# A change to a kernel

A Trainium2 kernel in raw Bass. Each change is traced through the code before it is run; then its result is given, and at the end why.

## The inputs

From the reference program:

~~~python
D_MODEL = 1024
BATCH = 1
SEQ = 2048
DEPTH = 1
N_META = 16
RWKV_WIDTH = D_MODEL // 2
HEAD_DIM = 64
RWKV_HEADS = RWKV_WIDTH // HEAD_DIM
W_LORA = 64
A_LORA = 64
G_LORA = 128
RWKV_PROJ = 3 * RWKV_WIDTH + W_LORA + A_LORA + G_LORA
RWKV_SPLITS = [RWKV_WIDTH, 2 * RWKV_WIDTH, 3 * RWKV_WIDTH, 3 * RWKV_WIDTH + W_LORA, 3 * RWKV_WIDTH + W_LORA + A_LORA]
GN_EPS = 64e-5
S5_WIDTH = D_MODEL // 2
S5_GROUP = 16
S5_GROUPS = S5_WIDTH // S5_GROUP
S5_STATE = 64
N_BRANCH = 2
PROJ_WIDTH = RWKV_PROJ + S5_WIDTH + N_BRANCH * D_MODEL
D_FF = 2816
CONV_W = 3
RMS_EPS = 1e-6
kernel_name = "rwkv7_s5_gated_hybrid_block"
~~~

The reference program's inputs, by name, type and shape:

~~~text
x: float32 [1, 2048, 1024]
meta_tokens: float32 [16, 1024]
norm_mix_pre: float32 [1, 1024]
norm_mix_post: float32 [1, 1024]
w_in: float32 [1, 1024, 4352]
rwkv_shift_mu: float32 [1, 1792]
rwkv_w0: float32 [1, 512]
rwkv_w_up: float32 [1, 64, 512]
rwkv_a0: float32 [1, 512]
rwkv_a_up: float32 [1, 64, 512]
rwkv_g_up: float32 [1, 128, 512]
rwkv_k_k: float32 [1, 512]
rwkv_k_a: float32 [1, 512]
rwkv_r_k: float32 [1, 8, 64]
rwkv_ln_gain: float32 [1, 512]
rwkv_ln_bias: float32 [1, 512]
rwkv_w_branch: float32 [1, 512, 1024]
s5_lambda_re: float32 [1, 32, 64]
s5_lambda_im: float32 [1, 32, 64]
s5_log_dt: float32 [1, 32]
s5_b_re: float32 [1, 32, 64, 16]
s5_b_im: float32 [1, 32, 64, 16]
s5_c_re: float32 [1, 32, 16, 64]
s5_c_im: float32 [1, 32, 16, 64]
s5_d: float32 [1, 512]
s5_w_glu: float32 [1, 512, 2048]
w_out: float32 [1, 1024, 1024]
norm_ffn_pre: float32 [1, 1024]
norm_ffn_post: float32 [1, 1024]
ffn_w_up: float32 [1, 1024, 5632]
ffn_conv_w: float32 [1, 3, 2816]
ffn_conv_b: float32 [1, 2816]
ffn_w_down: float32 [1, 2816, 1024]
~~~

## The kernel

This version passes the check below. Parts that the changes do not touch are left out, as marked.

~~~python
import math
from contextlib import ExitStack
import concourse.bass as bass
from concourse import mybir
F32 = mybir.dt.float32
F32R = mybir.dt.float32r
BF16 = mybir.dt.bfloat16
ALU = mybir.AluOpType
ACT = mybir.ActivationFunctionType
P = 128
D_MODEL, SEQ, N_META = 1024, 2048, 16
T = N_META + SEQ
KD = D_MODEL // P
SLOTS = 2
RMS_EPS, GN_EPS = 1e-6, 64e-5
RWKV_WIDTH, HEAD_DIM = D_MODEL // 2, 64
PAIRS = RWKV_WIDTH // P
# ... lines 18 to 35 left out
N_TOK = T // N_BLOCKS
COLUMNS = (("mu", M_RWKV), ("w0", PAIRS), ("a0", PAIRS), ("k_k", PAIRS), ("k_a", PAIRS), ("r_k", PAIRS), ("ln_g", PAIRS),
           ("ln_b", PAIRS), ("ffn_pre", KD), ("conv_w", CONV_W * M_FF), ("conv_b", M_FF))
COL = {name: sum(n for _, n in COLUMNS[:j]) for j, (name, _) in enumerate(COLUMNS)}
# ... lines 40 to 52 left out
    rows_loaded, gain_loaded, squares_done, std_ready, rstd_ready, unit_ready, turned, hi_ready, lo_ready, eps_ready = sems(
        name, [("rows_loaded", ROWS), "gain_loaded", "squares_done", "std_ready", "rstd_ready", "unit_ready", "turned",
               "hi_ready", "lo_ready", "eps_ready"])
    with ExitStack() as ctx:
        sb = lambda n, shape, dt: ctx.enter_context(nc.sbuf_tensor(f"{name}_{n}", shape, dt))
# ... lines 58 to 60 left out
        squares = sb("squares", [P, D_MODEL], BF16)
        stat = sb("stat", [P, ROWS, 3], F32)
        eps = sb("eps", [P, 1], F32)
        block = ctx.enter_context(nc.Block())
# ... lines 65 to 68 left out
        def _(sp):
            for t, at, n in TILES:
                if t >= ROWS:
                    sp.wait_ge(unit_ready, t - ROWS + 1)
                sp.dma_start(rows[0:n, t % ROWS, :], src[at:at + n, :]).then_inc(rows_loaded[t % ROWS], 16)
                if t == 0:
                    sp.dma_start(gains[:], gain_rows).then_inc(gain_loaded, 16)
# ... lines 76 to 119 left out
        def _(pe):
            for t, at, n in TILES:
                pe.wait_ge(unit_ready, t + 1)
                if t >= TURNS:
                    pe.wait_ge(lo_ready, t - TURNS + 1)
                for k in range(KD):
                    mm = nc.tensor.transpose(turned_ps(t, n)[:, k, :], unit[0:n, t % UNITS, k * P:(k + 1) * P], ident[0:n, 0:n])
                mm.then_inc(turned, 1)
# ... lines 128 to 133 left out
def in_projection(nc, name, sems, psum, x_hi, x_lo, w_tiles, mu, s5_small, s5_bc, s5_tab, s5_u, s5_y, rwkv_out, gate_out, ident):
# ... lines 135 to 145 left out
    G, H, C, N = S5_GROUPS, S5_GROUP, S5_CHUNK, S5_CHUNKS
# ... lines 147 to 151 left out
    with ExitStack() as ctx:
        sb = lambda n, shape, dt=F32: ctx.enter_context(nc.sbuf_tensor(f"{name}_{n}", shape, dt))
# ... lines 154 to 190 left out
        block = ctx.enter_context(nc.Block())
# ... lines 192 to 418 left out
        def _(dve):
# ... lines 420 to 537 left out
            def tables(k):
                gs = bass.ds(2 * k, TWO)
                mult, sub, add = ALU.mult, ALU.subtract, ALU.add
# ... lines 541 to 618 left out
            def tile(m, i, v, kind):
# ... lines 620 to 626 left out
                if kind == "rwkv":
# ... lines 628 to 633 left out
                    V.scalar_tensor_tensor(mixed[:, v, :], mixed[:, v, :], mu[:, bass.ds(r, 1)], pre[:, 2:2 + T],
                                           ALU.mult, ALU.add).then_inc(mixed_ready, 1)
# ... lines 636 to 644 left out
            tile_loop(dve, tile, scan_begins)
def rwkv_prepare(nc, name, sems, psum, proj, lora, cols, prep, bonus_out, gate_out, chunk_decay):
    (loaded, lora_loaded, lora_ready, constants_ready, zeroed, ones_ready,
# ... lines 648 to 664 stand in the diff
    WIDE = SPAN[0]
    with ExitStack() as ctx:
        sb = lambda n, shape, dt=F32: ctx.enter_context(nc.sbuf_tensor(f"{name}_{n}", shape, dt))
        ups = sb("ups", [P, 2, RWKV_WIDTH])
# ... lines 669 to 677 stand in the diff
        one_less = sb("one_less", [P, PAIRS])
        block = ctx.enter_context(nc.Block())
        col = lambda key, j: cols[:, COL[key] + j:COL[key] + j + 1]
# ... lines 681 to 685 left out
        blocks = lambda t: t.rearrange("p (n c) -> p n c", n=BLOCKS)
        ORDER = ("w", "a", "g", "bonus", "norm")
        banks_of = lambda which, s, n: banks((ORDER.index(which) + s) % 2, n)
        @block.sync
        def _(sp):
            tokens = lambda h: slice(START[h], START[h] + SPAN[h])
            def load(s, j, h, n):
                if s >= RKV_SLOTS:
                    sp.wait_ge(bonus_ready, s - RKV_SLOTS + 1)
                sp.dma_start(rkv[:, s % RKV_SLOTS, :, 0:n], proj[j:3 * PAIRS:PAIRS, :, tokens(h)].rearrange("a p t -> p a t")).then_inc(loaded[s % RKV_SLOTS], 16)
            sp.dma_start(ups[:], lora).then_inc(lora_loaded, 16)
            sp.dma_start(low[:], proj[3 * PAIRS:3 * PAIRS + 2].rearrange("a p t -> p a t")).then_inc(lora_loaded, 16)
# ... lines 698 to 705 stand in the diff
                sp.wait_ge(bonus_ready, s + 1)
                sp.dma_start(bonus_out[j][:, tokens(h)], bonus[:, h, 0:n]).then_inc(bonus_stored[h], 16)
                for unit in units(s + RKV_SLOTS, min(s + RKV_SLOTS + 1, UNITS)):
                    load(*unit)
            for h in range(2):
                for stored in (gate_stored, roles_stored, bonus_stored):
                    sp.wait_ge(stored[h], 16 * PAIRS)
        @block.tensor
# ... lines 714 to 751 left out
        def _(act):
# ... lines 753 to 755 left out
            def first_steps(s, j, h, n):
# ... lines 757 to 760 left out
                nc.scalar.activation(blocks(sig[:, h, 0:n]), banks_of("w", s, n), ACT.Sigmoid, bias=col("w0", j)).then_inc(sig_ready, 1)
                act.wait_ge(a_summed, s + 1)
                if s >= 2:
                    act.wait_ge(kk_a, s - 1)
                nc.scalar.activation(blocks(a[:, h, 0:n]), banks_of("a", s, n), ACT.Sigmoid, bias=col("a0", j)).then_inc(a_ready, 1)
# ... lines 766 to 775 stand in the diff
                nc.scalar.activation(work[:, h, 0:n], kk[:, h, 0:n], ACT.Square).then_inc(kk_squared, 1)
            for unit in units(0, 2):
                first_steps(*unit)
            for s, j, h, n in units():
# ... lines 780 to 783 left out
                nc.scalar.activation(sig[:, h, 0:n], cs[:, h, 0:n], ACT.Exp, scale=-DECAY).then_inc(decay_exp, 1)
                nc.scalar.activation(cs_prev[:, h, 0:n], cs_prev[:, h, 0:n], ACT.Exp, scale=-DECAY).then_inc(prev_exp, 1)
                act.wait_ge(decay_exp, s + 1)
                nc.scalar.activation(cs[:, h, 0:n], cs[:, h, 0:n], ACT.Exp, scale=DECAY).then_inc(grow_exp, 1)
# ... lines 788 to 794 left out
        def _(dve):
# ... lines 796 to 826 left out
            for s, j, h, n in units():
                r, v = rkv[:, s % RKV_SLOTS, 0, 0:n], rkv[:, s % RKV_SLOTS, 2, 0:n]
                kk_, work_, a_, bonus_ = kk[:, h, 0:n], work[:, h, 0:n], a[:, h, 0:n], bonus[:, h, 0:n]
# ... lines 830 to 839 left out
                V.tensor_tensor(role[:, h, ROLE_K, 0:n], bonus_, cs[:, h, 0:n], ALU.mult).then_inc(role_k, 1)
                dve.wait_ge(norm_inverted, s + 1)
                V.tensor_tensor(kk_, kk_, work_, ALU.mult).then_inc(kk_normed, 1)
                dve.wait_ge(kk_normed, s + 1)
                dve.wait_ge(prev_exp, s + 1)
                V.scalar_tensor_tensor(role[:, h, ROLE_A, 0:n], kk_, -1.0, cs_prev[:, h, 0:n], ALU.mult, ALU.mult).then_inc(role_a, 1)
                V.tensor_tensor(kk_, kk_, a_, ALU.mult).then_inc(kk_a, 1)
                dve.wait_ge(kk_a, s + 1)
                V.tensor_tensor(role[:, h, ROLE_B, 0:n], kk_, cs[:, h, 0:n], ALU.mult).then_inc(role_b, 1)
                for unit in units(s + 2, min(s + 3, UNITS)):
                    dve.wait_ge(role_b, s + 1)
# ... lines 851 to 873 stand in the diff
        heads_ar = sb("heads_ar", [P, 4, 2, PAIRS, 2, S])
        heads_bkv = sb("heads_bkv", [P, LANES, 3, PAIRS, 2, S])
        grams = sb("grams", [P, 4, 3, PAIRS, P])
        toks = sb("toks", [P, 4, 3, PAIRS, P])
        pairs_ar = sb("pairs_ar", [P, LANES, PAIRS, 2, S])
        l_t = sb("l_t", [P, LANES, PAIRS, P])
        x = sb("x", [P, LANES, PAIRS, P])
        q = sb("q", [P, LANES, PAIRS, P])
# ... lines 882 to 887 left out
        y_bd = sb("y_bd", [P, PAIRS, 2, HEAD_DIM])
        stat = sb("stat", [P, 4, PAIRS])
        eps = sb("eps", [P, 1])
        flat = sb("flat", [P, 2, PAIRS, LANES * S])
        post = sb("post", [P, 2, 2, PAIRS, LANES * S])
        block = ctx.enter_context(nc.Block())
        LEVELS, FIRST_LEVELS = 5, 3
        WIDE = LANES * S
# ... lines 896 to 899 left out
        MASKED = 9
        LX, XQ = (0, 2), (1, 3)
# ... lines 902 to 907 stand in the diff
            if not isinstance(c, int) or c > 0:
                eng.wait_ge(sem, per * c)
        def seen(g, lane):
            return g - 1 if lane == 0 else g
        def chunk_of(g, lane):
            return 2 * g - 1 if lane == 0 else 2 * g
        def first(c):
            return isinstance(c, int) and c == 0
        def groups(eng, step):
            step(0, 0, 0, (1,), BOTH)
            with eng.Fori(0, (GROUPS - 3) // 2) as i:
                step(2 * i + 1, 1, i, BOTH, BOTH)
                step(2 * i + 2, 0, i + 1, BOTH, BOTH)
            step(GROUPS - 2, 1, (GROUPS - 3) // 2, BOTH, BOTH)
            step(GROUPS - 1, 0, (GROUPS - 1) // 2, BOTH, ())
        @block.sync
        def _(sp):
# ... lines 925 to 931 left out
            def load_pre(g, lane):
# ... lines 933 to 936 left out
                for q, r in enumerate((ROLE_A, ROLE_R)):
                    sp.dma_start(pairs_ar[:, lane, :, q, S - n:S], prep[r][:, :, bass.ds(t0, n)].rearrange("j p t -> p j t")).then_inc(pre_loaded[lane], 16)
                for q, src in enumerate((prep[ROLE_B], prep[ROLE_K], v_dram)):
                    load(heads_bkv[:, lane, q], src, t0, n, pre_loaded[lane])
            def load_main(g, parity, lane):
                c, v = chunk_of(g, lane), slot(parity, lane)
                t0, n = tokens_of(c)
                again = not isinstance(g, int) or c >= 4
                if again:
                    sp.wait_ge(w_done, c - 3)
                load(heads_ar[:, v, 0], prep[ROLE_A], t0, n, a_loaded[v])
                if again:
                    sp.wait_ge(y_done, c - 3)
                load(heads_ar[:, v, 1], prep[ROLE_R], t0, n, r_loaded[v])
# ... lines 951 to 981 stand in the diff
            T_ = nc.tensor
            pre_role = lambda lane, r, j: heads_bkv[:, lane, {ROLE_B: 0, ROLE_K: 1, ROLE_V: 2}[r], j].rearrange("p h c -> p (h c)")
            main_role = lambda v, r, j: heads_ar[:, v, {ROLE_A: 0, ROLE_R: 1}[r], j].rearrange("p h c -> p (h c)")
            def grams_of(lane, v, k):
                at(pe, pre_loaded[lane], 128, k, 128)
# ... lines 987 to 1002 left out
            def lx(lane, v, k, l):
# ... lines 1004 to 1011 left out
            def xq(lane, v, k, l, last):
# ... lines 1013 to 1023 left out
            def turn_x(lane, v, k, l):
# ... lines 1025 to 1028 left out
            def main_w(g, parity, lane, loads, pairs):
                c, v, k = chunk_of(g, lane), slot(parity, lane), seen(g, lane)
                if pairs[0] == 0:
                    before = loads - 1 if v == slot(0, 0) else loads
                    pe.wait_ge(a_loaded[v], 32 * before + 32)
                    at(pe, toks_ready[lane], 3, k, 3)
                    at(pe, toks_ready[1], 3, seen(g, 1), 3)
                    at(pe, masked[lane], MASKED, k, MASKED)
                    at(pe, m_ready, 1, c, 1)
                    done(pe, w_ready, 1, c)
                for j in pairs:
                    T_.matmul(bank(4)[:, j, :], grams[:, v, 0, j, :], toks[:, v, V_PLACE, j, :], start=True, stop=False)
                    mm = T_.matmul(bank(4)[:, j, :], main_role(v, ROLE_A, j), m[:, (lane + 1) % 2, j, :], start=False, stop=True)
                if pairs[-1] == PAIRS - 1:
                    mm.then_inc(w_done, 1)
            def main_u(g, parity, lane):
                c, v, k = chunk_of(g, lane), slot(parity, lane), seen(g, lane)
                at(pe, x_ready[lane], LEVELS, k, LEVELS)
                at(pe, w_ready, 1, c, 1)
                done(pe, u_ready, 1, c)
                for j in range(PAIRS):
                    mm = T_.matmul(bank(5)[:, j, :], x_t[:, v, j, :], w[:, j, :], start=True, stop=True)
                mm.then_inc(u_done, 1)
            def main_m(g, parity, lane, pairs):
                c, v = chunk_of(g, lane), slot(parity, lane)
                if pairs[0] == 0:
                    at(pe, u_ready, 1, c, 1)
                    done(pe, m_half, 1, c)
                    done(pe, y_flat, 2, c)
                for j in pairs:
                    T_.matmul(bank(6)[:, j, :], toks[:, v, K_PLACE, j, :], toks[:, v, V_PLACE, j, :], start=True, stop=False)
                    mm = T_.matmul(bank(6)[:, j, :], toks[:, v, B_PLACE, j, :], u[:, j, :], start=False, stop=True)
                if pairs[-1] == PAIRS - 1:
                    mm.then_inc(m_done, 1)
# ... lines 1063 to 1075 left out
            def turn_y(c, states):
                at(pe, normed, 2, c, 2)
                pe.wait_ge(m_half, states)
                at(pe, y_flat, 2, c, 2)
                for j in range(PAIRS):
                    mm = T_.transpose(bank(6)[:, j, :], y_bd[:, j].rearrange("p h c -> p (h c)"), ident)
                mm.then_inc(y_turned, 1)
# ... lines 1083 to 1119 left out
            def step(g, parity, loads, mains, pres):
                n, o = g + 1, 1 - parity
                has_a = 0 in mains
                b = chunk_of(g, 1)
                pb = b - 2
                has_pb = not isinstance(g, int) or g >= 1
                two, four = ((0, 1), (2, 3)), (0, 1, 2, 3)
                next_loads = loads + 1 if parity == 1 else loads
                ys = lambda lane, pairs: main_y(g, parity, lane, loads, pairs)
                ws = lambda lane, pairs: main_w(g, parity, lane, loads, pairs)
                if not pres:
                    main_u(g, parity, 0)
                    main_m(g, parity, 0, four)
                    ys(0, four)
                    turn_y(pb, b)
                    ws(1, four)
                    main_u(g, parity, 1)
                    ys(1, four)
                    turn_y(b - 1, b)
                    turn_y(b, b)
                    return
                place = pre_head(n, o, pres, (lambda: main_u(g, parity, 0)) if has_a else lambda: None,
                                 (lambda: main_m(g, parity, 0, four)) if has_a else lambda: None)
# ... lines 1143 to 1174 stand in the diff
            pe.wait_ge(masks_loaded, 16)
            levels(pre_head(0, 0, (1,)), lambda l, chain: None, FIRST_LEVELS)
            for sem, n in ((lx_done, FIRST_LEVELS), (xq_done, FIRST_LEVELS), (xt_turned, FIRST_LEVELS - 1)):
                pe.wait_ge(sem[1], n)
                pe.sem_inc(sem[1], LEVELS - FIRST_LEVELS)
            groups(pe, step)
        @block.vector
# ... lines 1182 to 1206 stand in the diff
                    V.tensor_tensor(dst[rows, :, h * S:(h + 1) * S], bank(b)[rows, :, q * S:(q + 1) * S],
                                    masks[rows, mk, h * S:(h + 1) * S].unsqueeze(1).broadcast_to([64, PAIRS, S]), ALU.mult).then_inc(masked[lane], 1)
            def masks_first(n, parity, lane):
                k, v = seen(n, lane), slot(parity, lane)
                at(dve, grams_done[lane], 2, k, 1)
                c = chunk_of(n, lane)
                if not isinstance(n, int) or c >= 4:
# ... lines 1214 to 1229 left out
            def updates(n, parity, lanes, l, last=LEVELS - 1):
                for lane in lanes:
                    at(dve, xq_done[lane], LEVELS, seen(n, lane), l + 1)
                    dst = x[:, lane] if l < last else x_t[:, slot(parity, lane)]
                    V.tensor_tensor(dst, dst, bank(XQ[lane]), ALU.add).then_inc(x_ready[lane], 1)
# ... lines 1235 to 1242 left out
            def norm_mean(c):
                at(dve, y_ready, 2, c, 2)
                V.tensor_reduce(stat[:, 0, :], y[:], mybir.AxisListType.X, ALU.add).then_inc(norm_own, 1)
                at(dve, norm_own, OWN, c, 1)
                V.tensor_scalar(stat[:, 0, :], stat[:, 0, :], 1.0 / HEAD_DIM, None, ALU.mult).then_inc(norm_own, 1)
                at(dve, norm_own, OWN, c, 2)
                V.tensor_tensor(y[:], y[:], wide_stat(0), ALU.subtract).then_inc(norm_own, 1)
            def norm_squares(c):
                at(dve, sq_ready, 1, c, 1)
                V.tensor_reduce(stat[:, 1, :], y_sq[:], mybir.AxisListType.X, ALU.add).then_inc(norm_own, 1)
            def norm_divide(c):
                at(dve, std_done, 1, c, 1)
                V.reciprocal(stat[:, 3, :], stat[:, 2, :]).then_inc(norm_own, 1)
                at(dve, norm_own, OWN, c, 5)
                done(dve, y_turned, 1, c)
# ... lines 1258 to 1276 stand in the diff
                has_pb = not isinstance(g, int) or g >= 1
                if not pres:
                    state(a, 1)
                    for c in (b - 2, a, b):
# ... lines 1281 to 1291 stand in the diff
                if has_a:
# ... lines 1293 to 1325 stand in the diff
            groups(dve, step)
        @block.scalar
        def _(act):
            A = nc.scalar
            A.preload_act_table(ACT.Sqrt)
            act.sem_inc(y_flat, 2)
            act.sem_inc(lo_ready, 2)
            def toks_out(n, parity, lane):
                k, v = seen(n, lane), slot(parity, lane)
                for t, (_, place) in enumerate(TOKS):
                    at(act, toks_done[lane], 3, k, t + 1)
                    A.activation(toks[:, v, place], bank(TOK_BANKS[lane][t]), ACT.Copy).then_inc(toks_ready[lane], 1)
# ... lines 1338 to 1340 left out
            def turned_x(n, parity, lanes, l):
                for lane in lanes:
                    at(act, xt_turned[lane], LEVELS - 1, seen(n, lane), l + 1)
                    A.activation(x_t[:, slot(parity, lane)], bank(LX[lane]), ACT.Copy).then_inc(xt_ready[lane], 1)
            def w_out(c):
                at(act, w_done, 1, c, 1)
                done(act, u_done, 1, c)
                A.activation(w[:], bank(4), ACT.Copy).then_inc(w_ready, 1)
            def u_out(c):
                at(act, u_done, 1, c, 1)
                done(act, y_done, 1, c)
                A.activation(u[:], bank(5), ACT.Copy).then_inc(u_ready, 1)
            def y_out_of(c):
                at(act, y_done, 1, c, 1)
                done(act, normed, 2, c)
                for h in range(2):
                    rows = slice(h * 64, (h + 1) * 64)
                    A.activation(y[rows], bank(7)[rows, :, h * 64:(h + 1) * 64], ACT.Copy).then_inc(y_ready, 1)
            def squares(c):
                at(act, norm_own, 5, c, 3)
                A.activation(y_sq[:], y[:], ACT.Square).then_inc(sq_ready, 1)
            def deviation(c):
                at(act, norm_own, 5, c, 4)
                A.activation(stat[:, 2, :], stat[:, 1, :], ACT.Sqrt, scale=1.0 / HEAD_DIM, bias=eps[:]).then_inc(std_done, 1)
            def y_flat_out(g, parity, lane):
                c = chunk_of(g, lane)
                at(act, y_turned, 1, c, 1)
                act.wait_ge(lo_ready, g + 1)
# ... lines 1369 to 1376 stand in the diff
                has_a = 0 in mains
                a, b = chunk_of(g, 0), chunk_of(g, 1)
                pb = b - 2
                has_pb = not isinstance(g, int) or g >= 1
                if not pres:
                    u_out(a)
# ... lines 1383 to 1401 stand in the diff
                    toks_out(n, o, lane)
# ... lines 1403 to 1428 stand in the diff
            x1_out(0, 1)
            for l in range(FIRST_LEVELS - 1):
# ... lines 1431 to 1438 stand in the diff
            ("act_loaded", 2), "act_split_hi", "act_split_lo", "weight_loaded", "split_hi", "split_lo", "a_done", "glu_done", "a_mixed", "sig_ready", "za_used",
            "term_ready", "mixed_ready", "gate_a_loaded", ("gate_b_loaded", 2), ("stored", 2)])
    with ExitStack() as ctx:
        sb = lambda n, shape, dt: ctx.enter_context(nc.sbuf_tensor(f"{name}_{n}", shape, dt))
        y_hi = sb("y_hi", [P, K4, T], F32R)
        y_lo = sb("y_lo", [P, K4, T], F32R)
# ... lines 1445 to 1449 left out
        gate = sb("gate", [P, 2, T], F32)
# ... lines 1451 to 1453 left out
        block = ctx.enter_context(nc.Block())
# ... lines 1455 to 1470 left out
        def _(sp):
# ... lines 1472 to 1480 left out
            def load_gate_b(m, h):
                cols = slice(h * (T // 2), (h + 1) * (T // 2))
# ... lines 1483 to 1516 left out
        def _(pe):
# ... lines 1518 to 1524 left out
            def tile(m, i, u):
                pe.wait_ge(split_hi, m + 1)
                pe.wait_ge(split_lo, m + 1)
                for n in range(N_BLOCKS):
                    pe.wait_ge(a_mixed, m * N_BLOCKS + n + N_BLOCKS - A_BANKS + 1)
                    cols = slice(a_first + n * N_TOK, a_first + (n + 1) * N_TOK)
                    product(psum[:, a_bank(n), 0:N_TOK], u, 0,
                            lambda k: ((w_hi, ya_hi[:, k, cols]), (w_hi, ya_lo[:, k, cols]), (w_lo, ya_hi[:, k, cols]))).then_inc(a_done, 1)
                for n in range(N_BLOCKS):
                    cols = slice(n * N_TOK, (n + 1) * N_TOK)
# ... lines 1535 to 1572 left out
        def _(dve):
# ... lines 1574 to 1586 left out
            def tile(m, i, u):
                dve.wait_ge(stored[u], 16 * i + 16)
                dve.wait_ge(gate_a_loaded, 16 * m + 16)
                for n in range(N_BLOCKS):
                    if isinstance(m, int) and m == 0 and n < 3:
                        split_activations(n)
                    cols = slice(n * N_TOK, (n + 1) * N_TOK)
# ... lines 1594 to 1596 left out
                for n in range(N_BLOCKS):
                    cols = slice(n * N_TOK, (n + 1) * N_TOK)
# ... lines 1599 to 1613 left out
def token_projection(nc, name, sems, psum, acts, first_col, w_dram, k_tiles, passes, gain, residual, out, out_first, meta_tile, next_norm=None):
# ... lines 1615 to 1619 left out
    weight_loaded, w_hi_done, w_lo_done, k_done, acts_loaded, acts_hi, acts_lo, evacuated, rows_loaded, summed, \
        squares_done, std_ready, rstd_ready, scaled, finished, stored, gain_loaded, eps_ready = sems(name, [
# ... lines 1622 to 1627 left out
        sb = lambda n, shape, dt: ctx.enter_context(nc.sbuf_tensor(f"{name}_{n}", shape, dt))
# ... lines 1629 to 1635 left out
        squares = sb("squares", [P, D_MODEL], BF16)
        stat = sb("stat", [P, SLOTS, 3], F32)
        eps = sb("eps", [P, 1], F32)
# ... lines 1639 to 1645 left out
        block = ctx.enter_context(nc.Block())
# ... lines 1647 to 1652 left out
            def step(i, u):
                after = args(i + u, 1 - u)
                if ahead and after:
                    ahead(*after)
                if body:
                    body(*args(i, u))
# ... lines 1659 to 1845 left out
def ffn_up(nc, name, sems, psum, x, x_hi, x_lo, w_tiles, conv_w, conv_b, hidden_out):
# ... lines 1847 to 1849 left out
    with ExitStack() as ctx:
        sb = lambda n, shape, dt: ctx.enter_context(nc.sbuf_tensor(f"{name}_{n}", shape, dt))
# ... lines 1852 to 1856 left out
        block = ctx.enter_context(nc.Block())
# ... lines 1858 to 1869 left out
        def _(sp):
            def load(m):
                sp.wait_ge(split_lo, m + 1)
                sp.dma_start(weight[:], w_tiles[bass.ds(m, 1)].rearrange("o p a k c -> p (o a k) c")).then_inc(weight_loaded, 16)
            def store(m, u):
                sp.wait_ge(b_used, m * N_BLOCKS + 2 * N_BLOCKS)
                sp.dma_start(hidden_out[bass.ds(m, 1)].rearrange("o p t -> p (o t)"), hidden[:, u, :]).then_inc(stored[u], 16)
            for u in range(SLOTS):
                sp.sem_inc(stored[u], 16)
            for u in range(SLOTS):
                load(u)
            with sp.Fori(1, M_FF // 2) as i:
                for u in range(SLOTS):
                    load(2 * i + u)
                    store(2 * i - 2 + u, u)
            for u in range(SLOTS):
                store(2 * LAST + u, u)
            for u in range(SLOTS):
                sp.wait_ge(stored[u], 16 * M_FF // 2 + 16)
# ... lines 1889 to 1938 left out
        def _(dve):
# ... lines 1940 to 1954 left out
            def tile(m, i, u):
# ... lines 1956 to 1967 left out
                for n in range(N_BLOCKS):
                    skip = N_META if n == 0 else 0
                    cols = hidden[:, u, n * N_TOK - N_META + skip:(n + 1) * N_TOK - N_META]
# ... lines 1971 to 1973 left out
def hybrid_block(nc, ins, out):
    dram = lambda name, shape: nc.dram_tensor("scratch_" + name, shape, F32).ap()
    rwkv_proj = dram("rwkv_proj", [M_RWKV, P, T])
    gates = dram("gates", [M_GATE, P, T])
    s5_u = dram("s5_u", [P, S5_GROUPS, S5_CHUNKS])
    roles = dram("roles", [4, PAIRS, P, T])
    bonus = dram("bonus", [PAIRS, P, T])
    rwkv_gate = dram("rwkv_gate", [PAIRS, P, T])
# ... lines 1982 to 1986 left out
    with ExitStack() as ctx:
        in_use = []
        def sems(prefix, names):
            def new(n):
                in_use.append(nc.alloc_semaphore(f"{prefix}_{n}"))
                return in_use[-1]
            return [new(n) if isinstance(n, str) else [new(f"{n[0]}{j}") for j in range(n[1])] for n in names]
# ... lines 1994 to 1997 left out
        psum = ctx.enter_context(nc.psum_tensor("psum", [P, 8, 512], F32))
        cols_t = ctx.enter_context(nc.sbuf_tensor("cols_sb", [P, N_COLS], F32))
        ident_t = ctx.enter_context(nc.sbuf_tensor("ident_sb", [P, P], F32))
        decay_t = ctx.enter_context(nc.sbuf_tensor("chunk_decay", [P, PAIRS, CHUNKS], F32))
        cols, ident, decay = cols_t[:], ident_t[:], decay_t[:]
        consts_loaded, = sems("main", ["consts_loaded"])
        with nc.Block() as block:
            @block.sync
            def _(sp):
                sp.dma_start(cols, ins["columns"]).then_inc(consts_loaded, 16)
                sp.dma_start(ident, ins["identity"]).then_inc(consts_loaded, 16)
                sp.wait_ge(consts_loaded, 32)
        def normed_part(name, stack):
            return stack.enter_context(nc.sbuf_tensor(name, [P, KD, T], F32R))
        with ExitStack() as inner:
            x_hi, x_lo = normed_part("x_hi", inner), normed_part("x_lo", inner)
            norm_transpose(nc, "pre", sems, psum, ins["h0"], ins["mix_pre"], x_hi, x_lo, ident)
            in_projection(nc, "proj", sems, psum, x_hi, x_lo, ins["w_in_tiles"], cols[:, COL["mu"]:COL["mu"] + M_RWKV],
                          ins["s5_small"], ins["s5_bc"], s5_tab, s5_u, s5_y, rwkv_proj, gates, ident)
        stage_ends()
        rwkv_prepare(nc, "prep", sems, psum, rwkv_proj, ins["lora"], cols, roles, bonus, rwkv_gate, decay)
# ... lines 2019 to 2025 stand in the diff
            h_normed = inner.enter_context(nc.sbuf_tensor("h_normed", [P, KD, T], F32))[:]
            token_projection(nc, "mixout", sems, psum, mixed, N_META, ins["w_out"], KD, 1, ins["mix_post"], ins["h0"], h1, N_META, True,
                             (h_normed, cols[:, COL["ffn_pre"]:COL["ffn_pre"] + KD], ident))
            stage_ends()
        with ExitStack() as inner:
            h_lo, h_hi = normed_part("h_lo", inner), normed_part("h_hi", inner)
            ffn_up(nc, "up", sems, psum, h_normed, h_hi, h_lo, ins["w_up_tiles"], cols[:, COL["conv_w"]:COL["conv_w"] + CONV_W * M_FF],
                   cols[:, COL["conv_b"]:COL["conv_b"] + M_FF], hidden)
        token_projection(nc, "down", sems, psum, hidden, 0, ins["w_down"], M_FF // 2, 2, ins["ffn_post"], h1, out, 0, False)
# ... lines 2035 to 2078 left out
def kernel(**inputs):
# ... lines 2080 to 2084 left out
    ins = {name: nc.dram_tensor(f"in_{name}", a.shape, F32, kind="ExternalInput").ap() for name, a in arrays.items()}
# ... lines 2086 to 2089 left out
~~~

## The check

Each version is built for the chip and then run in the instruction-level simulator with its race detector on. The run must end, and the outputs must be finite and agree with the reference within bounds. A version can fail by a data race, a semaphore race, a deadlock, NaN or inf, wrong values, a read of memory that it has not written, or a refusal by the build. The simulator fills memory that was never written with NaN and refuses most reads of bytes that still belong to an earlier tile. The race detector takes semaphore waits and drains, with what follows from them, as order. Queue order serves between TensorE's matmuls and transposes, except in the row-tile case below; on another engine it does not order a compute instruction's write after an earlier compute instruction's read, whatever the distance. It also counts as data races, when nothing orders them, two engines on one PSUM bank and 32-partition quadrant, reads included; two matmuls from different row tiles of one tiling mode into one bank and quadrant; and two Pool instructions in which different Q7 cores both read or both write the same 16 partitions, the cores being counted from each operand's start partition. A wait on an engine's compute instruction covers its earlier compute instructions. Most reads of SBUF or PSUM bytes last written under another tensor's name are refused, padding included.

## Change 1, to the kernel above

~~~diff
--- before.py
+++ after.py
@@ -648,17 +648,17 @@
      w_summed, a_summed, g_summed, norm_summed, bonus_summed,
      sig_ready, a_ready, gate_ready, kk_squared, prev_exp, decay_exp, grow_exp, chunk_copied, norm_log,
      kk_scaled, scanned, prev_ready, factor_ready, key_ready, role_k, role_r, norm_capped, norm_inverted, kk_normed,
-     role_a, kk_a, role_b, rk_ready, bonus_raw, bonus_ready, scaled_ready, roles_stored, bonus_stored, gate_stored) = sems(name, [
+     role_a, kk_a, role_b, rk_ready, bonus_ready, roles_stored, bonus_stored, gate_stored) = sems(name, [
          ("loaded", 3), "lora_loaded", "lora_ready", "constants_ready", "zeroed", "ones_ready",
          "w_summed", "a_summed", "g_summed", "norm_summed", "bonus_summed",
          "sig_ready", "a_ready", "gate_ready", "kk_squared", "prev_exp", "decay_exp", "grow_exp", "chunk_copied", "norm_log",
          "kk_scaled", "scanned", "prev_ready", "factor_ready", "key_ready", "role_k", "role_r", "norm_capped", "norm_inverted",
-         "kk_normed", "role_a", "kk_a", "role_b", "rk_ready", "bonus_raw", "bonus_ready", "scaled_ready", ("roles_stored", 2), ("bonus_stored", 2),
+         "kk_normed", "role_a", "kk_a", "role_b", "rk_ready", "bonus_ready", ("roles_stored", 2), ("bonus_stored", 2),
          ("gate_stored", 2)])
     DECAY = math.exp(-0.5)
     UNITS = 2 * PAIRS
     BLOCKS = 4
-    RKV_SLOTS, GATE_SLOTS = 3, 3
+    RKV_SLOTS = 3
     FIRST = (CHUNKS + 1) // 2
     SPAN = (N_META + (FIRST - 1) * CHUNK, T - N_META - (FIRST - 1) * CHUNK)
     START = (0, SPAN[0])
@@ -669,9 +669,8 @@
         low = sb("low", [P, 2, T])
         rkv = sb("rkv", [P, RKV_SLOTS, 3, WIDE])
         sig, a, cs, cs_prev, kk, work, bonus = (sb(n, [P, 2, WIDE]) for n in ("sig", "a", "cs", "cs_prev", "kk", "work", "bonus"))
-        gate = sb("gate", [P, GATE_SLOTS, WIDE])
+        gate = sb("gate", [P, 2, WIDE])
         rk = sb("rk", [P, 2, WIDE])
-        scaled = sb("scaled", [P, 2, WIDE])
         role = sb("role", [P, 2, 4, WIDE])
         mask = sb("mask", [P, T])
         heads = sb("heads", [P, P])
@@ -698,8 +697,8 @@
             for unit in units(0, RKV_SLOTS):
                 load(*unit)
             for s, j, h, n in units():
-                sp.wait_ge(scaled_ready, s + 1)
-                sp.dma_start(gate_out[j][:, tokens(h)], scaled[:, h, 0:n]).then_inc(gate_stored[h], 16)
+                sp.wait_ge(gate_ready, s + 1)
+                sp.dma_start(gate_out[j][:, tokens(h)], gate[:, h, 0:n]).then_inc(gate_stored[h], 16)
                 for ready in (role_k, role_r, role_a, role_b):
                     sp.wait_ge(ready, s + 1)
                 sp.dma_start(prep[:, j, :, tokens(h)].rearrange("r p t -> p r t"), role[:, h, :, 0:n]).then_inc(roles_stored[h], 16)
@@ -766,10 +765,7 @@
                 act.wait_ge(g_summed, s + 1)
                 if s >= 2:
                     act.wait_ge(gate_stored[h], 16 * (s // 2))
-                nc.scalar.activation(blocks(scaled[:, h, 0:n]), banks_of("g", s, n), ACT.Copy, scale=col("ln_g", j)).then_inc(scaled_ready, 1)
-                if s >= GATE_SLOTS:
-                    act.wait_ge(bonus_ready, s - GATE_SLOTS + 1)
-                nc.scalar.activation(blocks(gate[:, s % GATE_SLOTS, 0:n]), banks_of("g", s, n), ACT.Copy).then_inc(gate_ready, 1)
+                nc.scalar.activation(blocks(gate[:, h, 0:n]), banks_of("g", s, n), ACT.Copy).then_inc(gate_ready, 1)
                 act.wait_ge(kk_scaled, s + 1)
                 if s >= 2:
                     act.wait_ge(kk_normed, s - 1)
@@ -851,23 +847,20 @@
                     scale_kk(*unit)
                 dve.wait_ge(bonus_summed, s + 1)
                 dve.wait_ge(role_k, s + 1)
-                V.tensor_tensor(blocks(bonus_), banks_of("bonus", s, n), blocks(v), ALU.mult).then_inc(bonus_raw, 1)
-                dve.wait_ge(bonus_raw, s + 1)
-                dve.wait_ge(gate_ready, s + 1)
-                V.scalar_tensor_tensor(bonus_, bonus_, col("ln_b", j), gate[:, s % GATE_SLOTS, 0:n], ALU.add, ALU.mult).then_inc(bonus_ready, 1)
-def rwkv_chunks(nc, name, sems, psum, prep, v_dram, chunk_decay, masks_dram, bonus_dram, gate_dram, y_hi, y_lo, ident):
+                V.tensor_tensor(blocks(bonus_), banks_of("bonus", s, n), blocks(v), ALU.mult).then_inc(bonus_ready, 1)
+def rwkv_chunks(nc, name, sems, psum, prep, v_dram, chunk_decay, masks_dram, bonus_dram, gate_dram, cols, y_hi, y_lo, ident):
     NC_, S = CHUNKS, CHUNK
     LANES = 2
     GROUPS = (NC_ + 1) // LANES
-    (masks_loaded, pre_loaded, a_loaded, r_loaded, cleared, grams_cleared, eps_set) = sems(name, [
-        "masks_loaded", ("pre_loaded", LANES), ("a_loaded", 4), ("r_loaded", 4), "cleared", "grams_cleared", "eps_set"])
+    (masks_loaded, pre_loaded, a_loaded, r_loaded, cleared, main_cleared, late_cleared, grams_cleared, eps_set) = sems(name, [
+        "masks_loaded", ("pre_loaded", LANES), ("a_loaded", 4), ("r_loaded", 4), "cleared", "main_cleared", "late_cleared", "grams_cleared", "eps_set"])
     (grams_done, masked, q_init, toks_done, toks_ready, x1_turned, x1_ready, lx_done, q_ready, xq_done, x_ready, xt_turned, xt_ready) = sems(name + "_pre", [
         ("grams_done", LANES), ("masked", LANES), ("q_init", LANES), ("toks_done", LANES), ("toks_ready", LANES), ("x1_turned", LANES), ("x1_ready", LANES),
         ("lx_done", LANES), ("q_ready", LANES), ("xq_done", LANES), ("x_ready", LANES), ("xt_turned", LANES), ("xt_ready", LANES)])
     (w_done, w_ready, u_done, u_ready, m_done, m_half, m_ready, y_done, y_ready, norm_own, sq_ready, std_done, normed, y_turned, y_flat,
-     post_loaded, scaled, shifted, hi_ready, lo_ready) = sems(name + "_main", [
+     post_loaded, affine_ready, shifted, scaled, hi_ready, lo_ready) = sems(name + "_main", [
         "w_done", "w_ready", "u_done", "u_ready", "m_done", "m_half", "m_ready", "y_done", "y_ready", "norm_own", "sq_ready", "std_done", "normed",
-        "y_turned", "y_flat", ("post_loaded", 2), "scaled", "shifted", "hi_ready", "lo_ready"])
+        "y_turned", "y_flat", ("post_loaded", 2), "affine_ready", "shifted", "scaled", "hi_ready", "lo_ready"])
     with ExitStack() as ctx:
         sb = lambda n, shape, dt=F32: ctx.enter_context(nc.sbuf_tensor(f"{name}_{n}", shape, dt))
         masks = sb("masks", [P, 8, P])
@@ -902,6 +895,7 @@
         wide = lambda mk: masks[:, mk, :].unsqueeze(1).broadcast_to([P, PAIRS, P])
         bank = lambda b: psum[:, b, :].rearrange("p (j c) -> p j c", j=PAIRS)
         slot = lambda parity, lane: 2 * parity + lane
+        col = lambda key, j: cols[:, COL[key] + j:COL[key] + j + 1]
         def at(eng, sem, per, c, n):
             eng.wait_ge(sem, per * c + n)
         def done(eng, sem, per, c):
@@ -951,31 +945,32 @@
             def load_post(g, parity):
                 t0, n = (0, N_META) if isinstance(g, int) and g == 0 else (g * WIDE + (N_META - WIDE), WIDE)
                 if not isinstance(g, int) or g >= 2:
-                    sp.wait_ge(shifted, g - 1)
+                    sp.wait_ge(scaled, g - 1)
                 for q, src in enumerate((gate_dram, bonus_dram)):
                     sp.dma_start(post[:, parity, q, :, WIDE - n:WIDE], src[:, :, bass.ds(t0, n)].rearrange("j p t -> p j t")).then_inc(post_loaded[parity], 16)
             sp.wait_ge(cleared, 2)
             load_pre(0, 1)
-            sp.wait_ge(cleared, 6)
-            load_main(0, 0, 1)
+            sp.wait_ge(cleared, 3)
             load_pre(1, 0)
             load_pre(1, 1)
-            sp.wait_ge(cleared, 8)
-            load_post(0, 0)
+            sp.wait_ge(main_cleared, 1)
+            load_main(0, 0, 1)
+            sp.wait_ge(late_cleared, 4)
             for lane in BOTH:
                 load_main(1, 1, lane)
-            load_post(1, 1)
+            load_post(0, 0)
             load_pre(2, 0)
             load_pre(2, 1)
             for lane in BOTH:
                 load_main(2, 0, lane)
+            load_post(1, 1)
             with sp.Fori(0, (GROUPS - 3) // 2) as i:
                 for at_group, parity in ((2 * i + 2, 0), (2 * i + 3, 1)):
-                    load_post(at_group, parity)
                     for lane in BOTH:
                         load_pre(at_group + 1, lane)
                     for lane in BOTH:
                         load_main(at_group + 1, 1 - parity, lane)
+                    load_post(at_group, parity)
             load_post(GROUPS - 1, 0)
         @block.tensor
         def _(pe):
@@ -1143,32 +1138,37 @@
                 def fill(l, chain):
                     if l == 0:
                         if chain is lx and has_a:
-                            ys(0, two[0])
+                            ys(0, (0, 1))
                         if chain is xq and has_a:
-                            ys(0, two[1])
-                        if chain is turn_x:
-                            ws(1, two[0])
+                            ys(0, (2,))
+                        if chain is turn_x and has_a:
+                            ys(0, (3,))
                     if l == 1:
                         if chain is lx:
-                            ws(1, two[1])
-                        if chain is xq and has_pb:
-                            turn_y(pb, b)
+                            ws(1, (0,))
+                        if chain is xq:
+                            ws(1, (1, 2))
                         if chain is turn_x:
-                            main_u(g, parity, 1)
+                            ws(1, (3,))
+                            if has_pb:
+                                turn_y(pb, b)
                     if l == 2:
                         if chain is lx:
+                            main_u(g, parity, 1)
+                        if chain is xq:
                             main_m(g, parity, 1, two[0])
+                        if chain is turn_x:
+                            main_m(g, parity, 1, two[1])
+                    if l == 3:
                         if chain is xq:
-                            main_m(g, parity, 1, two[1])
+                            ys(1, (0,))
                         if chain is turn_x:
-                            ys(1, (0,))
-                    if l == 3:
-                        ys(1, ({lx: 1, xq: 2, turn_x: 3}[chain],))
+                            ys(1, (1,))
                     if l == 4:
                         if chain is lx:
-                            main_w(n, o, 0, next_loads, two[0])
+                            ys(1, (2, 3))
                         if chain is xq:
-                            main_w(n, o, 0, next_loads, two[1])
+                            main_w(n, o, 0, next_loads, four)
                         if chain is turn_x and has_a:
                             turn_y(b - 1, b + 1)
                 levels(place, fill)
@@ -1182,25 +1182,11 @@
         def _(dve):
             V = nc.vector
             V.memset(pairs_ar[:, 1].rearrange("p b c d -> p (b c d)"), 0.0).then_inc(cleared, 1)
-            V.memset(heads_bkv[:, 1].rearrange("p b c d e -> p (b c d e)"), 0.0).then_inc(cleared, 1)
-            V.memset(heads_ar[:, 1].rearrange("p b c d e -> p (b c d e)"), 0.0).then_inc(cleared, 1)
-            V.memset(heads_bkv[:, 0].rearrange("p b c d e -> p (b c d e)"), 0.0).then_inc(cleared, 1)
             V.memset(l_t[:].rearrange("p a b c -> p (a b c)"), 0.0).then_inc(grams_cleared, 1)
             V.memset(grams[:, 1].rearrange("p b c d -> p (b c d)"), 0.0).then_inc(grams_cleared, 1)
-            V.memset(post[:, 0].rearrange("p b c d -> p (b c d)"), 0.0).then_inc(cleared, 1)
-            V.memset(flat[:, 0].rearrange("p c d -> p (c d)"), 0.0).then_inc(cleared, 1)
+            V.memset(eps[:], GN_EPS).then_inc(eps_set, 1)
             dve.wait_ge(grams_cleared, 2)
             dve.wait_ge(masks_loaded, 16)
-            def clear_rest():
-                V.memset(m[:], 0.0).then_inc(m_ready, 1)
-                V.memset(eps[:], GN_EPS).then_inc(eps_set, 1)
-                V.memset(y_bd[:], 0.0).then_inc(eps_set, 1)
-                V.memset(heads_ar[:, 2:4].rearrange("p a b c d e -> p (a b c d e)"), 0.0).then_inc(cleared, 1)
-                V.memset(heads_ar[:, 0].rearrange("p b c d e -> p (b c d e)"), 0.0).then_inc(cleared, 1)
-                for v in (2, 3, 0):
-                    V.memset(grams[:, v].rearrange("p b c d -> p (b c d)"), 0.0).then_inc(grams_cleared, 1)
-                dve.wait_ge(eps_set, 2)
-                dve.wait_ge(grams_cleared, 5)
             def mask_product(lane, dst, b, q, mk):
                 for h in range(2):
                     rows = slice(h * 64, (h + 1) * 64)
@@ -1258,19 +1244,7 @@
                 for h in range(2):
                     rows = slice(h * 64, (h + 1) * 64)
                     V.tensor_tensor(y_bd[rows, :, h, :], y[rows], wide_stat(3)[rows], ALU.mult).then_inc(normed, 1)
-            def gained(g, parity, loads):
-                chunks = 2 * g + 1
-                dve.wait_ge(y_flat, 2 * chunks + 2)
-                dve.wait_ge(post_loaded[parity], 32 * loads + 32)
-                V.tensor_tensor(flat[:, parity], flat[:, parity], post[:, parity, 0], ALU.mult).then_inc(scaled, 1)
-                dve.wait_ge(scaled, g + 1)
-                V.tensor_tensor(flat[:, parity], flat[:, parity], post[:, parity, 1], ALU.add).then_inc(shifted, 1)
-            def low_part(g, parity):
-                dve.wait_ge(hi_ready, g + 1)
-                at_cols = bass.ds(g * WIDE, WIDE)
-                V.tensor_tensor(y_lo[:, :, at_cols], flat[:, parity], y_hi[:, :, at_cols].bitcast(F32), ALU.subtract).then_inc(lo_ready, 1)
             def step(g, parity, loads, mains, pres):
-                last_loads = loads if parity == 1 else loads - 1
                 n, o = g + 1, 1 - parity
                 has_a = 0 in mains
                 a, b = chunk_of(g, 0), chunk_of(g, 1)
@@ -1281,11 +1255,9 @@
                         norm_mean(c)
                         norm_squares(c)
                         norm_divide(c)
-                        if c != a:
-                            q, s_ = (g - 1, o) if c != b else (g, parity)
-                            gained(q, s_, last_loads if c != b else loads)
-                            low_part(q, s_)
                     return
+                if has_pb:
+                    norm_mean(b - 2)
                 masks_first(n, o, 0)
                 masks_first(n, o, 1)
                 masks_rest(n, o, 0)
@@ -1293,33 +1265,27 @@
                     state(a, 1)
                 masks_rest(n, o, 1)
                 if has_pb:
-                    norm_mean(b - 2)
+                    norm_squares(b - 2)
                 for l in range(LEVELS):
                     products(n, pres, l)
+                    updates(n, o, pres, l)
                     if l == 0 and has_pb:
-                        norm_squares(b - 2)
-                    if l == 1 and has_pb:
                         norm_divide(b - 2)
+                    if l == 1 and has_a:
+                        norm_mean(a)
                     if l == 2 and has_a:
-                        norm_mean(a)
-                    if l == 3 and has_pb:
-                        gained(g - 1, o, last_loads)
+                        norm_squares(a)
                     if l == 3:
                         state(b, 0)
                         if has_a:
-                            norm_squares(a)
-                    if l == 4 and has_a:
-                        norm_divide(a)
-                    updates(n, o, pres, l)
-                    if l == 4 and has_pb:
-                        low_part(g - 1, o)
+                            norm_divide(a)
             masks_first(0, 0, 1)
             masks_rest(0, 0, 1)
             for l in range(FIRST_LEVELS):
                 products(0, (1,), l)
                 updates(0, 0, (1,), l, FIRST_LEVELS - 1)
-                if l == 0:
-                    clear_rest()
+            dve.wait_ge(late_cleared, 5)
+            dve.wait_ge(grams_cleared, 5)
             for sem in (q_ready, x_ready):
                 dve.wait_ge(sem[1], FIRST_LEVELS)
                 dve.sem_inc(sem[1], LEVELS - FIRST_LEVELS)
@@ -1369,8 +1335,13 @@
                 for h in range(2):
                     rows = slice(h * 64, (h + 1) * 64)
                     A.activation(flat[rows, parity, :, lane * S:(lane + 1) * S], bank(6)[rows, :, h * 64:(h + 1) * 64], ACT.Copy).then_inc(y_flat, 1)
+            def affine(g, parity):
+                chunks = 2 * g + 1
+                act.wait_ge(y_flat, 2 * chunks + 2)
+                for j in range(PAIRS):
+                    A.activation(flat[:, parity, j], flat[:, parity, j], ACT.Identity, bias=col("ln_b", j), scale=col("ln_g", j)).then_inc(affine_ready, 1)
             def high_part(g, parity):
-                act.wait_ge(shifted, g + 1)
+                act.wait_ge(scaled, g + 1)
                 A.activation(y_hi[:, :, bass.ds(g * WIDE, WIDE)], flat[:, parity], ACT.Copy).then_inc(hi_ready, 1)
             def step(g, parity, loads, mains, pres):
                 n, o = g + 1, 1 - parity
@@ -1383,19 +1354,23 @@
                     squares(pb)
                     deviation(pb)
                     y_out_of(a)
+                    w_out(b)
                     y_flat_out(g - 1, o, 1)
-                    high_part(g - 1, o)
-                    w_out(b)
                     squares(a)
                     deviation(a)
                     u_out(b)
+                    affine(g - 1, o)
                     y_out_of(b)
                     y_flat_out(g, parity, 0)
                     squares(b)
                     deviation(b)
+                    high_part(g - 1, o)
                     y_flat_out(g, parity, 1)
+                    affine(g, parity)
                     high_part(g, parity)
                     return
+                if has_pb:
+                    squares(pb)
                 if has_a:
                     u_out(a)
                 for lane in pres:
@@ -1403,26 +1378,27 @@
                 for lane in pres:
                     x1_out(n, lane)
                 if has_pb:
-                    squares(pb)
+                    deviation(pb)
                 turned_x(n, o, pres, 0)
-                if has_pb:
-                    deviation(pb)
+                if has_a:
+                    y_out_of(a)
+                turned_x(n, o, pres, 1)
                 w_out(b)
-                turned_x(n, o, pres, 1)
-                u_out(b)
                 if has_pb:
                     y_flat_out(g - 1, o, 1)
-                if has_a:
-                    y_out_of(a)
-                turned_x(n, o, pres, 2)
+                u_out(b)
                 if has_a:
                     squares(a)
+                turned_x(n, o, pres, 2)
+                if has_pb:
+                    affine(g - 1, o)
+                if has_a:
                     deviation(a)
                 turned_x(n, o, pres, 3)
+                y_out_of(b)
+                w_out(chunk_of(n, 0))
                 if has_pb:
                     high_part(g - 1, o)
-                w_out(chunk_of(n, 0))
-                y_out_of(b)
                 if has_a:
                     y_flat_out(g, parity, 0)
             toks_out(0, 0, 1)
@@ -1431,8 +1407,38 @@
                 turned_x(0, 0, (1,), l)
             act.wait_ge(xt_ready[1], FIRST_LEVELS - 1)
             act.sem_inc(xt_ready[1], LEVELS - FIRST_LEVELS)
-            act.wait_ge(eps_set, 2)
+            act.wait_ge(eps_set, 1)
             groups(act, step)
+        @block.gpsimd
+        def _(pool):
+            G = nc.gpsimd
+            G.memset(heads_bkv[:, 1].rearrange("p b c d e -> p (b c d e)"), 0.0).then_inc(cleared, 1)
+            G.memset(heads_bkv[:, 0].rearrange("p b c d e -> p (b c d e)"), 0.0).then_inc(cleared, 1)
+            G.memset(heads_ar[:, 1].rearrange("p b c d e -> p (b c d e)"), 0.0).then_inc(main_cleared, 1)
+            G.memset(m[:], 0.0).then_inc(m_ready, 1)
+            for v in (2, 3, 0):
+                G.memset(grams[:, v].rearrange("p b c d -> p (b c d)"), 0.0).then_inc(grams_cleared, 1)
+            G.memset(heads_ar[:, 2:4].rearrange("p a b c d e -> p (a b c d e)"), 0.0).then_inc(late_cleared, 1)
+            G.memset(heads_ar[:, 0].rearrange("p b c d e -> p (b c d e)"), 0.0).then_inc(late_cleared, 1)
+            G.memset(post[:, 0].rearrange("p b c d -> p (b c d)"), 0.0).then_inc(late_cleared, 1)
+            G.memset(flat[:, 0].rearrange("p c d -> p (c d)"), 0.0).then_inc(late_cleared, 1)
+            G.memset(y_bd[:], 0.0).then_inc(late_cleared, 1)
+            pool.wait_ge(late_cleared, 5)
+            def gained(g, parity, loads):
+                pool.wait_ge(affine_ready, PAIRS * g + PAIRS)
+                pool.wait_ge(post_loaded[parity], 32 * loads + 32)
+                G.tensor_tensor(flat[:, parity], flat[:, parity], post[:, parity, 1], ALU.add).then_inc(shifted, 1)
+                pool.wait_ge(shifted, g + 1)
+                G.tensor_tensor(flat[:, parity], flat[:, parity], post[:, parity, 0], ALU.mult).then_inc(scaled, 1)
+                pool.wait_ge(hi_ready, g + 1)
+                at_cols = bass.ds(g * WIDE, WIDE)
+                G.tensor_tensor(y_lo[:, :, at_cols], flat[:, parity], y_hi[:, :, at_cols].bitcast(F32), ALU.subtract).then_inc(lo_ready, 1)
+            def step(g, parity, loads, mains, pres):
+                if not isinstance(g, int) or g >= 1:
+                    gained(g - 1, 1 - parity, loads if parity == 1 else loads - 1)
+                if not pres:
+                    gained(g, parity, loads)
+            groups(pool, step)
 def branch_mix(nc, name, sems, psum, ya_hi, ya_lo, a_first, yb_dram, w_tiles, gates, mix_out):
     act_loaded, act_split_hi, act_split_lo, weight_loaded, split_hi, split_lo, a_done, glu_done, a_mixed, sig_ready, za_used, \
         term_ready, mixed_ready, gate_a_loaded, gate_b_loaded, stored = sems(name, [
@@ -2019,7 +2025,7 @@
         with ExitStack() as inner:
             before = 2 * CHUNK - N_META
             y_hi, y_lo = (inner.enter_context(nc.sbuf_tensor(n, [P, PAIRS, before + T], F32R)) for n in ("rwkv_y_hi", "rwkv_y_lo"))
-            rwkv_chunks(nc, "chunk", sems, psum, roles, rwkv_proj[2 * PAIRS:3 * PAIRS], decay, ins["chunk_masks"], bonus, rwkv_gate, y_hi, y_lo, ident)
+            rwkv_chunks(nc, "chunk", sems, psum, roles, rwkv_proj[2 * PAIRS:3 * PAIRS], decay, ins["chunk_masks"], bonus, rwkv_gate, cols, y_hi, y_lo, ident)
             stage_ends()
             branch_mix(nc, "mix", sems, psum, y_hi, y_lo, before, s5_y, ins["w_mix_tiles"], gates, mixed)
         with ExitStack() as inner:
~~~

### Trace

1. The diff in order.
- rwkv_prepare semaphores: `bonus_raw` and `scaled_ready` go. `gate` becomes `[P, 2, WIDE]`; `scaled` goes.
- rwkv_prepare sync: the gate store waits on `gate_ready` and reads `gate[:, h]`. ACT: one Copy instead of two. DVE: the bonus is one product that increments `bonus_ready`.
- rwkv_chunks signature gains `cols`. New semaphores are `main_cleared`, `late_cleared` and `affine_ready`.
- SP: `load_post` waits on `scaled`; the prologue waits are `cleared` 2, `cleared` 3, `main_cleared` 1 and `late_cleared` 4; `load_post` moves later.
- PE: the `fill` positions are redistributed.
- DVE: most memsets leave, as do `clear_rest`, `gained` and `low_part`; the norm steps move earlier.
- ACT: `affine` is added and the order changes.
- Pool: a new block with ten memsets, `gained`, and the low part.
- The call passes `cols`.

2. rwkv_prepare. The ACT write of `gate[:, h, 0:n]` for s >= 2 follows `act.wait_ge(gate_stored[h], 16 * (s // 2))`. At s=2, h=0 that is 16, the store of s=0. At s=7, h=1 it is 48, the third store of that half. DVE no longer reads `gate`, so losing the `bonus_ready` wait costs nothing there. The bonus product still follows `dve.wait_ge(role_k, s + 1)`, which closes the read of `bonus_` by the role product. SP stores after `bonus_ready`, and the rkv slot reload waits on the same count.

3. Arithmetic. Before: y·(ln_g·gate) + (bonus+ln_b)·gate. After: `affine` gives y·ln_g+ln_b, Pool adds `post[..., 1]` (bonus) and multiplies by `post[..., 0]` (gate). The source order `(gate_dram, bonus_dram)` matches these indices. The values are the same.

4. Who clears what, and on which semaphore? `cleared` is now raised by two engines:
- DVE: `V.memset(pairs_ar[:, 1]...).then_inc(cleared, 1)`
- Pool: `heads_bkv[:, 1]` then `heads_bkv[:, 0]`, each `.then_inc(cleared, 1)`.
The total is 3. SP does `sp.wait_ge(cleared, 2)` and then `load_pre(0, 1)`, which writes `pairs_ar[:, 1]` and `heads_bkv[:, 1]`. Two is meant to be DVE's one plus Pool's first. Does anything stop Pool's second memset from counting before DVE's? The Pool block opens with the memsets and has no wait before `pool.wait_ge(late_cleared, 5)`. Pool's two alone give 2, with the `pairs_ar` memset perhaps unfinished. Different increments can meet this wait. Before, all increments of `cleared` were DVE's, so each value named a fixed prefix.

5. `grams_cleared` has the same shape. DVE raises it for `l_t` and `grams[:, 1]`; Pool raises it three times for `grams[:, v]`, v in (2, 3, 0). DVE then does `dve.wait_ge(grams_cleared, 2)`, meant for its own two, ahead of mask products that write `l_t` and `grams[:, 1]`. Could Pool's increments fill the count? Pool's grams memsets follow only three other memsets and the `m` memset on its own queue. Nothing makes them wait for DVE, and nothing makes DVE's wait precede them. DVE 1 plus Pool 1, or Pool 2, satisfies it. The sizes make early arrival by Pool less likely in time (it first clears 1536+1536+1024 elements a partition plus `m`), but DVE's `masks_loaded` wait comes after this wait and adds no order. As with a DMA semaphore shared by two transfers in flight, which the Trainium skill's DMA page says can be filled by the wrong completions, the count does not identify its producers.

6. The other waits. `cleared` 3 and `grams_cleared` 5 are full totals. `late_cleared` is Pool only: heads_ar 2:4, heads_ar 0, post, flat, y_bd. SP's wait for 4 covers `post[:, 0]` at 3 and both heads_ar clears. `main_cleared` 1 covers `heads_ar[:, 1]`. `eps_set` is DVE only, total 1.

7. `m_ready`: Pool gives the first count and DVE's `state` the later ones. The first `state` comes after `dve.wait_ge(late_cleared, 5)`, whose Pool instruction follows the `m` memset, so the first count is ordered before any of DVE's. The same wait orders `y_bd` before the normed writes. For `flat[:, 0]`, ACT's first write comes after `y_turned`, which follows `normed` from DVE after that wait.

8. Pool `gained` for g: `affine_ready` 4g+4 matches four activations a group. `shifted` g+1 orders add before multiply across cores, and `scaled` g+1 releases `high_part`. ACT overwrites a `flat` slot only after `lo_ready` g+1, where the preset 2 makes that Pool's g-1 low parts, so group g-2 is done. `post` is reloaded at g after `scaled` g-1, which is group g-2's last read. Operands are all in SBUF, so Pool may touch them. The per-partition bias and scale of `affine` are a form ACTIVATE takes.

9. Deadlock? ACT's `high_part(g-1, o)` needs `scaled` g, hence `post` of g-1. In SP's loop `load_main(g+1)` precedes `load_post(g)` and waits for `y_done` 2g-1, which is lane 1 of group g-1. That is reached in step g-1 without `post` of g. In the last step, `turn_y(pb, b)` on PE needs DVE's divide of pb, which needs ACT's early `squares(pb)` and `deviation(pb)`. ACT's `y_out_of(b)` precedes `w_out(chunk_of(n, 0))`, and PE issues `ys(1, (2, 3))` before `main_w(n, ...)`. No cycle is visible; the bodies of `levels` and `main_y` are left out.

10. Weighing. The two partial waits are in the prologue, run once, and come before every loop. Their ambiguity is structural: two unordered engines increment one semaphore while a wait for less than the total is pending. On likely timing the intended increments arrive first at `grams_cleared`, and `cleared` 2 is likely one from each engine, so memory and values would probably come out right. What a detector of semaphore races should report is the wait itself. A data race on `pairs_ar` or `grams` is the consequence on other schedules and ranks second. The forecast is a semaphore race at `cleared` 2 or `grams_cleared` 2.

Verdict before the run: it fails with a semaphore race (chance of passing: 7 in 100).

### Result

The version failed with a semaphore race.

~~~text
SemaphoreRace: SP (I-5349) waits for semaphore $154 chunk_cleared >= 2, which can be met by Pool (I-8424) (incremented it to 1), Pool (I-8425) (incremented it to 2) and also by Pool (I-8424) (incremented it to 1), DVE (I-7293) (incremented it to 3): on hardware the wait may pass after either.
~~~

## Trying a fix

Step 4 found this: SP's wait for chunk_cleared >= 2 ($154) is met by Pool I-8424 and I-8425, or by I-8424 and DVE I-7293. Step 5 names the same slip in `grams_cleared`. A repair must give every partial wait a semaphore raised by one engine.

~~~diff
--- before.py
+++ after.py
@@ -853,6 +853,7 @@
     LANES = 2
     GROUPS = (NC_ + 1) // LANES
-    (masks_loaded, pre_loaded, a_loaded, r_loaded, cleared, main_cleared, late_cleared, grams_cleared, eps_set) = sems(name, [
-        "masks_loaded", ("pre_loaded", LANES), ("a_loaded", 4), ("r_loaded", 4), "cleared", "main_cleared", "late_cleared", "grams_cleared", "eps_set"])
+    (masks_loaded, pre_loaded, a_loaded, r_loaded, cleared, pairs_cleared, main_cleared, late_cleared, grams_cleared, late_grams_cleared, eps_set) = sems(name, [
+        "masks_loaded", ("pre_loaded", LANES), ("a_loaded", 4), ("r_loaded", 4), "cleared", "pairs_cleared", "main_cleared", "late_cleared",
+        "grams_cleared", "late_grams_cleared", "eps_set"])
     (grams_done, masked, q_init, toks_done, toks_ready, x1_turned, x1_ready, lx_done, q_ready, xq_done, x_ready, xt_turned, xt_ready) = sems(name + "_pre", [
         ("grams_done", LANES), ("masked", LANES), ("q_init", LANES), ("toks_done", LANES), ("toks_ready", LANES), ("x1_turned", LANES), ("x1_ready", LANES),
@@ -949,7 +950,8 @@
                 for q, src in enumerate((gate_dram, bonus_dram)):
                     sp.dma_start(post[:, parity, q, :, WIDE - n:WIDE], src[:, :, bass.ds(t0, n)].rearrange("j p t -> p j t")).then_inc(post_loaded[parity], 16)
+            sp.wait_ge(pairs_cleared, 1)
+            sp.wait_ge(cleared, 1)
+            load_pre(0, 1)
             sp.wait_ge(cleared, 2)
-            load_pre(0, 1)
-            sp.wait_ge(cleared, 3)
             load_pre(1, 0)
             load_pre(1, 1)
@@ -1182,5 +1184,5 @@
         def _(dve):
             V = nc.vector
-            V.memset(pairs_ar[:, 1].rearrange("p b c d -> p (b c d)"), 0.0).then_inc(cleared, 1)
+            V.memset(pairs_ar[:, 1].rearrange("p b c d -> p (b c d)"), 0.0).then_inc(pairs_cleared, 1)
             V.memset(l_t[:].rearrange("p a b c -> p (a b c)"), 0.0).then_inc(grams_cleared, 1)
             V.memset(grams[:, 1].rearrange("p b c d -> p (b c d)"), 0.0).then_inc(grams_cleared, 1)
@@ -1286,5 +1288,5 @@
                 updates(0, 0, (1,), l, FIRST_LEVELS - 1)
             dve.wait_ge(late_cleared, 5)
-            dve.wait_ge(grams_cleared, 5)
+            dve.wait_ge(late_grams_cleared, 3)
             for sem in (q_ready, x_ready):
                 dve.wait_ge(sem[1], FIRST_LEVELS)
@@ -1418,5 +1420,5 @@
             G.memset(m[:], 0.0).then_inc(m_ready, 1)
             for v in (2, 3, 0):
-                G.memset(grams[:, v].rearrange("p b c d -> p (b c d)"), 0.0).then_inc(grams_cleared, 1)
+                G.memset(grams[:, v].rearrange("p b c d -> p (b c d)"), 0.0).then_inc(late_grams_cleared, 1)
             G.memset(heads_ar[:, 2:4].rearrange("p a b c d e -> p (a b c d e)"), 0.0).then_inc(late_cleared, 1)
             G.memset(heads_ar[:, 0].rearrange("p b c d e -> p (b c d e)"), 0.0).then_inc(late_cleared, 1)
~~~

Each clearing semaphore now has one producer: `pairs_cleared` 1 and `grams_cleared` 2 come from DVE; `cleared` 2 and `late_grams_cleared` 3 come from Pool, so every partial wait names a fixed prefix. No wait exceeds its total. Two more semaphores are needed, which should fit. The remaining risks are a left-out wait on an old count and a later race or deadlock in the reordered steps that this message hid. Chance of passing: 82 in 100.

The patched version passed the check.

The run confirms the split semaphores; it was not made on a chip. The patch cures the fault and gives up no printed part of the change. The `grams_cleared` hunk was not tested alone. The sentence "A repair must give every partial wait a semaphore raised by one engine" is too strong: `m_ready` is still raised by Pool and DVE and passes, because Pool's increment is ordered before DVE's. Since the memset of `m` raises it, "Each clearing semaphore now has one producer" holds for the semaphores listed after it but not for `m_ready`.

## Why change 1 failed

With increments of 1, as here, a wait for a count below the total is safe only if each increment it does not count is ordered after the wait or after the counted increments. DVE's `pairs_ar` increment had neither order. Before the change every increment of `cleared` was DVE's, so 2 named a fixed prefix.

A chip could be harmed (not run). The Trainium skill's overview says engines run in parallel and synchronize only through semaphores. The DMA into `pairs_ar[:, 1]` could land before DVE's zeros and be wiped by them.

The trace in hindsight. Step 4 decided it. Step 5's second fault at `grams_cleared` 2 is real by the code, though not named in the message. The patched version no longer has it, since only DVE increments that semaphore there. Step 1's "ten memsets" is short: ten `G.memset` lines, but the loop over (2, 3, 0) makes twelve. Step 10's "`cleared` 2 is likely one from each engine" did not hold in the simulated run, where both Pool increments came before DVE's. Its claim that values would "probably come out right" was a guess, not run. Step 9 rested partly on the left-out `levels` and `main_y`. The passing run supports its finding of no deadlock and the arithmetic of step 3.

To carry over. When clears are moved from one engine to another, list the producers of each semaphore they increment. With increments of 1, as here, a wait for less than the total of two unordered engines does not say whose work is finished; give each engine its own semaphore there, or order the increments that the wait does not count after the wait or after those that it counts.
